# Transformer with stick-breaking attention, latent attention and product-key experts

A Trainium2 kernel in raw Bass, and a series of changes to it. Each change is traced through the code, then its result is given.

The kernel runs as a sequence of `phase` blocks; each allocates its own semaphores, gives every engine its own instruction stream, and ends with a barrier that clears those semaphores. In `stick_breaking` and `route` the engines loop over head pairs or heads with `Fori`, and each wait uses a count that grows with the loop index, with a `CREDIT` of 1 on the semaphores that a first trip would otherwise block on. `route` computes scores on the tensor engine, the scalar engine evacuates them, and the vector engine finds the best 16 through `top16`, whose dependent steps are ordered by `Chain.link`. `spread_gates` builds one-hot products in a ring of four PSUM banks; the scalar engine copies them into two alternating `out` buffers, and the sync engine stores each buffer to `gate_dram` with four DMAs. The semaphores `written0` and `written1` tell the scalar engine when each buffer may be overwritten.

## The inputs

The reference program's inputs, by name, type and shape:

~~~text
x: float32 [1, 512, 1024]
w_in: float32 [2, 1024, 1952]
g_cq: float32 [2, 256]
w_uq: float32 [2, 256, 768]
g_ckv: float32 [2, 128]
w_ukv: float32 [2, 128, 1024]
w_o: float32 [2, 1024, 1024]
ln1_g: float32 [2, 1024]
ln1_b: float32 [2, 1024]
peer_wq: float32 [2, 1024, 2048]
peer_keys: float32 [2, 8, 2, 128, 128]
peer_u: float32 [2, 16384, 1024]
peer_v: float32 [2, 16384, 1024]
ln2_g: float32 [2, 1024]
ln2_b: float32 [2, 1024]
~~~

## The kernel

This version passes the check below. Parts that the changes do not touch are left out, as marked.

~~~python
import math
from contextlib import ExitStack, contextmanager
import numpy as np
import concourse.bass as bass
from concourse import mybir
F32 = mybir.dt.float32
F32R = mybir.dt.float32r
U32 = mybir.dt.uint32
ALU = mybir.AluOpType
ACT = mybir.ActivationFunctionType
AX_X = mybir.AxisListType.X
P = 128
DEPTH = 2
S = 512
D = 1024
NT = S // P
ND = D // P
HALF = D // 2
HD = 64
PAIRS = 4
D_SB = 512
Q_RANK = 256
KV_RANK = 128
ROPE = 32
QK = HD + ROPE
LATENT0 = 3 * D_SB
LATENT = Q_RANK + KV_RANK
N_KEYS = 128
P_HEADS = 8
TOPK = 16
ALPHA = (2.0 * DEPTH) ** 0.25
LN_EPS = 1e-5
RMS_EPS = 1e-6
NEG = -3.0e38
PACK = {4: 0, 3: 512, 1: 896, 2: 1024}
PACKED = 1280
SB_AT = {s: PACK[NT - s] for s in range(NT)}
LA_AT = {t: PACK[t + 1] for t in range(NT)}
class Chain:
    def __init__(self, eng, sem, credit=0, passed=None):
        self.passed = passed
        self.eng, self.sem, self.credit, self.base, self.n = eng, sem, credit, credit, 0
    def link(self, instruction):
        instruction.then_inc(self.sem, 1)
        self.n += 1
        self.eng.wait_ge(self.sem, self.base + self.n)
    def link_plain(self, instruction):
        self.link(instruction)
        self.eng.sem_inc(self.passed, 1)
    def turn(self, i, per):
        self.base, self.n, self.per = i * per + self.credit, 0, per
    def turned(self, count):
        assert self.n == self.per, (self.n, self.per)
        self.base, self.n = count * self.per + self.credit, 0
@contextmanager
def phase(nc, names):
    with ExitStack() as ctx:
        sems = [ctx.enter_context(nc.semaphore(n)) for n in names]
        with nc.Block(no_gpsimd_drain=True) as block:
            yield (block, *sems)
        nums = sorted(s.num for s in sems)
        assert nums == list(range(nums[0], nums[0] + len(nums)))
        nc.all_engine_barrier(sems_to_clear=range(nums[0], nums[-1] + 1))
CREDIT = 1
def give_credit(block, sems):
    @block.gpsimd
    def _(pool):
        for sem in sems:
            pool.sem_inc(sem, CREDIT)
def cols(ap, start, n):
    return ap[:, start:start + n]
def make_constants(nc, c, rope_cos, rope_sin):
    with phase(nc, ["filled", "selected", "tables_in"]) as (block, filled, selected, tables_in):
        @block.gpsimd
        def _(pool):
            nc.gpsimd.memset(c.ident[:], 0.0).then_inc(filled, 1)
            nc.gpsimd.memset(c.neg_ones[:], -1.0).then_inc(filled, 1)
            nc.gpsimd.memset(c.neg_mask[:], 0.0).then_inc(filled, 1)
            nc.gpsimd.iota(c.count_keys[:], [[1, N_KEYS]], base=0, channel_multiplier=0,
                           allow_small_or_imprecise_dtypes=True)
            nc.gpsimd.iota(c.count_top[:], [[1, TOPK]], base=0, channel_multiplier=0,
                           allow_small_or_imprecise_dtypes=True)
            nc.gpsimd.memset(c.ones[:], 1.0)
            pool.wait_ge(filled, 3)
            nc.gpsimd.affine_select(out=c.ident[:], in_=c.ident[:], compare_op=ALU.not_equal, fill=1.0,
                                    base=0, pattern=[[-1, P]], channel_multiplier=1)
            nc.gpsimd.affine_select(out=c.neg_tri[:], in_=c.neg_ones[:], compare_op=ALU.is_ge, fill=0.0,
                                    base=0, pattern=[[-1, P]], channel_multiplier=1)
            nc.gpsimd.affine_select(out=c.neg_mask[:], in_=c.neg_mask[:], compare_op=ALU.is_ge, fill=NEG,
                                    base=0, pattern=[[-1, P]], channel_multiplier=1).then_inc(selected, 1)
        @block.sync
        def _(sp):
            sp.dma_start(c.cos[HD:QK, :], rope_cos).then_inc(tables_in, 16)
            sp.dma_start(c.sin[HD:QK, :], rope_sin).then_inc(tables_in, 16)
            sp.wait_ge(tables_in, 32)
def load_x(nc, c, x):
    with phase(nc, ["x_in"]) as (block, x_in):
        @block.sync
        def _(sp):
            sp.dma_start(c.x[:], x[0].rearrange("(t p) d -> p t d", p=P)).then_inc(x_in, 16)
            sp.wait_ge(x_in, 16)
def store_x(nc, c, out):
    with phase(nc, ["x_out"]) as (block, x_out):
        @block.sync
        def _(sp):
            sp.dma_start(out[0].rearrange("(t p) d -> p t d", p=P), c.x[:]).then_inc(x_out, 16)
            sp.wait_ge(x_out, 16)
# ... lines 108 to 110 left out
        def _(pe):
            for k in range(ND):
                if k >= 4:
                    pe.wait_ge(copied, k - 3)
                for t in range(NT):
                    mm = nc.tensor.transpose(c.psum[:, k % 4, t * P:(t + 1) * P],
                                             c.x[:, t, k * P:(k + 1) * P], c.ident[:])
                mm.then_inc(turned, 1)
        @block.scalar
        def _(act):
            for k in range(ND):
                act.wait_ge(turned, k + 1)
                nc.scalar.copy(c.xt[:, k, :], c.psum[:, k % 4, :]).then_inc(copied, 1)
# ... lines 124 to 126 left out
        def _(act):
            for k in range(ND):
                nc.scalar.copy(x_hi[:, k, :], c.xt[:, k, :]).then_inc(high_done, 1)
        @block.vector
        def _(dve):
            for k in range(ND):
                dve.wait_ge(high_done, k + 1)
                nc.vector.tensor_tensor(x_lo[:, k, :], c.xt[:, k, :], x_hi[:, k, :].bitcast(F32),
                                        ALU.subtract).then_inc(low_done, 1)
def latents(nc, c, m, l, w_in, g_cq, g_ckv):
    with ExitStack() as ctx:
        w = ctx.enter_context(nc.sbuf_tensor("w_lat", [P, ND, LATENT + ROPE], F32))
        w_swap = ctx.enter_context(nc.sbuf_tensor("w_lat_swap", [P, ND, ROPE], F32))
        g = ctx.enter_context(nc.sbuf_tensor("g_lat", [P, 3], F32))
        squares = ctx.enter_context(nc.sbuf_tensor("lat_squares", [P, NT, Q_RANK], F32))
        stat = ctx.enter_context(nc.sbuf_tensor("lat_stat", [P, 2, 2 * NT], F32))
        normed = ctx.enter_context(nc.sbuf_tensor("lat_normed", [P, NT, LATENT], F32))
        rot = ctx.enter_context(nc.sbuf_tensor("lat_rot", [P, S], F32))
        names = ["w_in_", "projected", "roped", "squared", "rooted", "dve_chain", "norm_done", "turned"]
        with phase(nc, names) as (block, loaded, projected, roped, squared, rooted, chain, norm_done, turned):
# ... lines 147 to 149 left out
            def _(sp):
                sp.dma_start(w[:], wl[:, :, LATENT0:]).then_inc(loaded, 16)
                sp.dma_start(w_swap[:, :, 0:ROPE // 2], wl[:, :, rope0 + ROPE // 2:]).then_inc(loaded, 16)
                sp.dma_start(w_swap[:, :, ROPE // 2:], wl[:, :, rope0:rope0 + ROPE // 2]).then_inc(loaded, 16)
                sp.dma_start(g[:, 0:2], g_cq[bass.ds(l, 1)].rearrange("o (c p) -> p (o c)", p=P),
                             allow_slow_non_contiguous=True).then_inc(loaded, 16)
                sp.dma_start(g[:, 2:3], g_ckv[bass.ds(l, 1)].rearrange("o (c p) -> p (o c)", p=P),
                             allow_slow_non_contiguous=True).then_inc(loaded, 16)
# ... lines 158 to 177 left out
            def _(act):
                for t in range(NT):
                    act.wait_ge(projected, t + 1)
                    nc.scalar.activation(squares[:, t, :], c.psum[:, t, 0:Q_RANK], ACT.Square,
                                         accum_out=stat[:, 0, t:t + 1]).then_inc(squared, 1)
                    act.wait_ge(squared, 2 * t + 1)
                    nc.scalar.activation(squares[:, t, 0:KV_RANK], c.psum[:, t, Q_RANK:LATENT], ACT.Square,
                                         accum_out=stat[:, 0, NT + t:NT + t + 1]).then_inc(squared, 1)
                act.wait_ge(chain, 2)
                nc.scalar.activation(stat[:, 0, :], stat[:, 1, :], ACT.Sqrt).then_inc(rooted, 1)
            @block.vector
            def _(dve):
# ... lines 190 to 197 left out
                for t in range(NT):
                    nc.vector.tensor_scalar(normed[:, t, 0:Q_RANK], c.psum[:, t, 0:Q_RANK],
                                            stat[:, 1, t:t + 1], None, ALU.mult)
                    nc.vector.tensor_scalar(normed[:, t, Q_RANK:], c.psum[:, t, Q_RANK:LATENT],
                                            stat[:, 1, NT + t:NT + t + 1], None, ALU.mult).then_inc(norm_done, 1)
                dve.wait_ge(roped, 2)
                nc.vector.tensor_tensor(rot[HD:QK, :], c.psum[HD:QK, 4, :], c.cos[HD:QK, :], ALU.mult)
# ... lines 205 to 211 left out
                ch.link(ins)
def stick_breaking(nc, c, m, l, w_in):
    with ExitStack() as ctx:
        def sb(name, shape):
            return ctx.enter_context(nc.sbuf_tensor(name, shape, F32))
        w = sb("sb_w", [P, 3, ND, P])
        q, k_ = sb("sb_q", [P, S]), sb("sb_k", [P, S])
        v = sb("sb_v", [P, NT, P])
        size = sb("sb_size", [P, 2, PACKED])
        soft = sb("sb_soft", [P, 2, PACKED])
        wts = sb("sb_wts", [P, 2, PACKED])
        names = ["w_here", "projected", "evacuated", "scored", "sized", "logged", "soft_done", "masked",
                 "summed", "weighed", "ready", "mixed", "stored", "act_chain", "passed"]
        with phase(nc, names) as (block, w_here, projected, evacuated, scored, sized, logged, soft_done,
                                  masked, summed, weighed, ready, mixed, stored, act_chain, passed):
            z = [c.flat[:, 1536 * e:1536 * e + PACKED] for e in range(2)]
            @block.sync
            def _(sp):
                with sp.Fori(0, PAIRS) as p:
                    sp.wait_ge(projected, p * 3 + CREDIT)
                    for n in range(3):
                        sp.dma_start(w[:, n], w_in[bass.ds(l, 1), :, bass.ds(p * P + n * D_SB, P)]
                                     .rearrange("o (c p) n -> p (o c) n", p=P)).then_inc(w_here, 16)
            @block.tensor
            def _(pe):
                with pe.Fori(0, PAIRS) as p:
                    pe.wait_ge(w_here, p * 48 + 48)
                    for n in range(2):
                        if n == 0:
                            pe.wait_ge(stored, p + CREDIT)
                        for k in range(ND):
                            mm = nc.tensor.matmul(c.psum[:, 6 + n, :], w[:, n, k, :], c.xt[:, k, :],
                                                  start=k == 0, stop=k == ND - 1)
                        mm.then_inc(projected, 1)
                    pe.wait_ge(evacuated, p * 3 + 1)
                    for t in range(NT):
                        for k in range(ND):
# ... lines 249 to 251 left out
                    mm.then_inc(projected, 1)
                    pe.wait_ge(evacuated, p * 3 + 2)
                    for e in range(2):
                        for s in (0, 1, 3, 2):
                            mm = nc.tensor.matmul(cols(z[e], SB_AT[s], S - s * P),
                                                  k_[HD * e:HD * (e + 1), s * P:(s + 1) * P],
                                                  q[HD * e:HD * (e + 1), s * P:], start=s != 3, stop=False,
                                                  skip_group_check=True)
                        mm.then_inc(scored, 1)
                    for e in range(2):
                        pe.wait_ge(masked, p * 2 + e + 1)
                        for j in range(NT):
                            for s in range(j + 1):
                                out = cols(z[e], SB_AT[s] + (j - s) * P, S - j * P)
                                mm = nc.tensor.matmul(out, (c.neg_tri if s == j else c.neg_ones)[:],
                                                      cols(soft[:, e], SB_AT[j], S - j * P),
                                                      start=False, stop=s == j, skip_group_check=True)
                        mm.then_inc(summed, 1)
                    pe.wait_ge(evacuated, p * 3 + 3)
                    for e in range(2):
                        pe.wait_ge(ready, p * 2 + e + 1)
                        for s in range(NT):
                            mm = nc.tensor.matmul(c.psum[HD * e:HD * (e + 1), 7, s * P:],
                                                  v[:, s, HD * e:HD * (e + 1)],
                                                  cols(wts[:, e], SB_AT[s], S - s * P),
                                                  start=s == 0, stop=s == NT - 1, skip_group_check=True)
                    mm.then_inc(mixed, 1)
            @block.scalar
            def _(act):
                with act.Fori(0, PAIRS) as p:
                    act.wait_ge(projected, p * 3 + 1 + CREDIT)
                    nc.scalar.mul(q[:], c.psum[:, 6, :], HD ** -0.5).then_inc(evacuated, 1)
                    act.wait_ge(projected, p * 3 + 2 + CREDIT)
                    nc.scalar.copy(k_[:], c.psum[:, 7, :]).then_inc(evacuated, 1)
                    act.wait_ge(projected, p * 3 + 3 + CREDIT)
                    nc.scalar.copy(v[:].rearrange("p t n -> p (t n)"), c.psum[:, 6, :]).then_inc(evacuated, 1)
                    for e in range(2):
                        act.wait_ge(scored, p * 2 + e + 1)
                        nc.scalar.activation(size[:, e], z[e], ACT.Abs).then_inc(sized, 1)
                        act.wait_ge(sized, p * 2 + e + 1)
                        nc.scalar.activation(size[:, e], size[:, e], ACT.Exp, scale=-1.0).then_inc(act_chain, 1)
                        act.wait_ge(act_chain, p * 2 + e + 1)
                        nc.scalar.activation(size[:, e], size[:, e], ACT.Ln, bias=c.ones[:, 0:1]).then_inc(logged, 1)
                    for e in range(2):
                        act.wait_ge(summed, p * 2 + e + 1)
                        nc.scalar.activation(wts[:, e], z[e], ACT.Exp).then_inc(weighed, 1)
                    act.wait_ge(mixed, p + 1)
                    nc.scalar.copy(m.mixed_t[:, bass.ds(p, 1), :].rearrange("p o t -> p (o t)"),
                                   c.psum[:, 7, :]).then_inc(stored, 1)
            @block.vector
            def _(dve):
                with dve.Fori(0, PAIRS) as p:
                    for e in range(2):
                        dve.wait_ge(logged, p * 2 + e + 1)
                        nc.vector.scalar_tensor_tensor(out=soft[:, e], in0=z[e], scalar=0.0, in1=size[:, e],
                                                       op0=ALU.max, op1=ALU.add).then_inc(soft_done, 1)
            @block.gpsimd
            def _(pool):
                for sem in (projected, stored):
                    pool.sem_inc(sem, CREDIT)
                with pool.Fori(0, PAIRS) as p:
                    for sem, done, tile in ((soft_done, masked, soft), (weighed, ready, wts)):
                        for e in range(2):
                            pool.wait_ge(sem, p * 2 + e + 1)
                            pool.sem_inc(passed, 1)
                            for s in range(NT):
                                diag = cols(tile[:, e], SB_AT[s], P)
                                ins = nc.gpsimd.affine_select(out=diag, in_=diag, compare_op=ALU.is_gt, fill=0.0,
                                                              base=0, pattern=[[1, P]], channel_multiplier=-1)
                            ins.then_inc(done, 1)
def latent_attention(nc, c, m, l, w_uq, w_ukv):
    with ExitStack() as ctx:
        def sb(name, shape):
            return ctx.enter_context(nc.sbuf_tensor(name, shape, F32))
        wq = sb("la_wq", [P, 2, 2, QK])
        wq_swap = sb("la_wq_swap", [P, 2, 2, ROPE])
        wkv = sb("la_wkv", [P, 2, 2, HD])
# ... lines 329 to 340 left out
        with phase(nc, names) as (block, w_here, q_made, k_made, v_made, q_out, k_out, v_out, scored, biased,
# ... lines 342 to 345 left out
            def _(sp):
                with sp.Fori(0, PAIRS) as p:
                    sp.wait_ge(v_made, p + CREDIT)
                    uq = w_uq[bass.ds(l, 1), :, bass.ds(p * 2 * QK, 2 * QK)].rearrange(
                        "o (c p) (e n) -> p (o c) e n", p=P, e=2)
                    for k in range(2):
                        sp.dma_start(wq[:, k], uq[:, k]).then_inc(w_here, 16)
                        sp.dma_start(wq_swap[:, k, :, 0:ROPE // 2], uq[:, k, :, HD + ROPE // 2:]).then_inc(w_here, 16)
                        sp.dma_start(wq_swap[:, k, :, ROPE // 2:], uq[:, k, :, HD:HD + ROPE // 2]).then_inc(w_here, 16)
                    sp.dma_start(wkv[:].rearrange("p e h n -> p (e h n)"),
                                 w_ukv[bass.ds(l, 1), :, bass.ds(p * 4 * HD, 4 * HD)]
                                 .rearrange("o p n -> p (o n)")).then_inc(w_here, 16)
            @block.tensor
            def _(pe):
                with pe.Fori(0, PAIRS) as p:
                    pe.wait_ge(w_here, p * 112 + 112)
                    pe.wait_ge(stored, p + CREDIT)
                    pe.wait_ge(turned_out, p * 2 + CREDIT)
                    for e in range(2):
                        for k in range(2):
                            nc.tensor.matmul(c.psum[0:QK, 6, :], wq[:, k, e, :], m.lat_t[:, k, :],
                                             start=k == 0, stop=k == 1)
                        for k in range(2):
                            mm = nc.tensor.matmul(c.psum[HD:QK, 7, :], wq_swap[:, k, e, :], m.lat_t[:, k, :],
                                                  start=k == 0, stop=k == 1)
                        mm.then_inc(q_made, 1)
                        mm = nc.tensor.matmul(c.psum[0:HD, 3 * e, :], wkv[:, e, 0, :], m.lat_t[:, 2, :],
                                              start=True, stop=True)
                        mm.then_inc(k_made, 1)
                        pe.wait_ge(q_out, p * 4 + 2 * e + 2)
                    for t in range(NT):
                        mm = nc.tensor.matmul(c.psum[:, 6, t * P:(t + 1) * P], m.lat_t[:, 2, t * P:(t + 1) * P],
                                              wkv[:, :, 1, :], start=True, stop=True)
                    mm.then_inc(v_made, 1)
                    for e in range(2):
                        pe.wait_ge(k_out, p * 2 + e + 1)
                        for t in (3, 2, 0, 1):
                            mm = nc.tensor.matmul(cols(sc[e], LA_AT[t], (t + 1) * P),
                                                  q[0:QK, e, t * P:(t + 1) * P], m.k_full[0:QK, e, 0:(t + 1) * P],
                                                  start=True, stop=True)
                        mm.then_inc(scored, 1)
                    for e in range(2):
                        pe.wait_ge(scaled, p * 2 + e + 1)
# ... lines 389 to 394 left out
                    for e in range(2):
                        pe.wait_ge(turned_out, p * 2 + e + 1 + CREDIT)
                        for s in range(NT):
                            mm = nc.tensor.matmul(c.psum[HD * e:HD * (e + 1), 7, s * P:],
                                                  v[:, s, HD * e:HD * (e + 1)],
                                                  cols(probs_t[:, e], SB_AT[s], S - s * P),
                                                  start=s == 0, stop=s == NT - 1, skip_group_check=True)
                    mm.then_inc(mixed, 1)
            @block.scalar
            def _(act):
                with act.Fori(0, PAIRS) as p:
                    for e in range(2):
                        act.wait_ge(q_made, p * 2 + e + 1)
                        nc.scalar.copy(q[0:HD, e, :], c.psum[0:HD, 6, :]).then_inc(q_out, 1)
                        act.wait_ge(k_made, p * 2 + e + 1)
# ... lines 410 to 470 left out
class Norm:
    def __init__(self, nc, ctx, name):
        def sb(part, shape):
            return ctx.enter_context(nc.sbuf_tensor(f"{name}_{part}", shape, F32))
        self.g, self.b = sb("g", [P, D]), sb("b", [P, D])
        self.stats, self.mv = sb("stats", [P, NT, 2, 6]), sb("mv", [P, NT, 2])
        self.var, self.root, self.rstd = sb("var", [P, NT]), sb("root", [P, NT]), sb("rstd", [P, NT])
def project_out(nc, c, m, l, w_o, ln_g, ln_b):
    with ExitStack() as ctx:
        w = ctx.enter_context(nc.sbuf_tensor("w_out", [P, ND, D], F32))
        ln = Norm(nc, ctx, "ln1")
        with phase(nc, ["w_here", "params_here", "projected", "dve_chain", "var_done", "rooted"]) as (
                block, w_here, params_here, projected, chain, ln.var_done, ln.rooted):
            @block.sync
            def _(sp):
                sp.dma_start(w[:], w_o[bass.ds(l, 1)].rearrange("o (c p) n -> p (o c) n", p=P)).then_inc(w_here, 16)
                sp.dma_start(ln.g[:], ln_g[bass.ds(l, 1)].broadcast_to([P, D])).then_inc(params_here, 16)
                sp.dma_start(ln.b[:], ln_b[bass.ds(l, 1)].broadcast_to([P, D])).then_inc(params_here, 16)
            @block.tensor
            def _(pe):
                pe.wait_ge(w_here, 16)
                for t in range(NT):
                    for h in range(2):
                        for k in range(ND):
                            mm = nc.tensor.matmul(c.psum[:, 2 * t + h, :], m.mixed_t[:, k, t * P:(t + 1) * P],
                                                  w[:, k, h * HALF:(h + 1) * HALF], start=k == 0, stop=k == ND - 1)
                        mm.then_inc(projected, 1)
            @block.vector
            def _(dve):
                ch = Chain(dve, chain)
                dve.wait_ge(params_here, 32)
                for t in range(NT):
                    for h in range(2):
                        dve.wait_ge(projected, 2 * t + h + 1)
                        half = c.x[:, t, h * HALF:(h + 1) * HALF]
                        ins = nc.vector.scalar_tensor_tensor(out=half, in0=half, scalar=ALPHA,
                                                             in1=c.psum[:, 2 * t + h, :], op0=ALU.mult, op1=ALU.add)
                    ch.link(ins)
                    layer_norm_steps(nc, dve, ch, c, ln, t, None)
            @block.scalar
            def _(act):
                for t in range(NT):
                    act.wait_ge(ln.var_done, t + 1)
                    nc.scalar.activation(ln.root[:, t:t + 1], ln.var[:, t:t + 1], ACT.Sqrt).then_inc(ln.rooted, 1)
# ... lines 515 to 520 left out
            def _(sp):
                sp.dma_start(ln.g[:], ln_g[bass.ds(l, 1)].broadcast_to([P, D])).then_inc(params_here, 16)
                sp.dma_start(ln.b[:], ln_b[bass.ds(l, 1)].broadcast_to([P, D])).then_inc(params_here, 16)
            @block.vector
            def _(dve):
                ch = Chain(dve, chain)
                dve.wait_ge(params_here, 32)
                for t in range(NT):
                    ch.link(nc.vector.scalar_tensor_tensor(out=c.x[:, t, :], in0=c.x[:, t, :], scalar=ALPHA,
                                                           in1=ffn[:, t, :], op0=ALU.mult, op1=ALU.add))
                    layer_norm_steps(nc, dve, ch, c, ln, t, None)
            @block.scalar
            def _(act):
                for t in range(NT):
                    act.wait_ge(ln.var_done, t + 1)
                    nc.scalar.activation(ln.root[:, t:t + 1], ln.var[:, t:t + 1], ACT.Sqrt).then_inc(ln.rooted, 1)
def route(nc, c, r, l, w_q, keys):
    with ExitStack() as ctx:
        def sb(name, shape, dt=F32):
            return ctx.enter_context(nc.sbuf_tensor(name, shape, dt))
# ... lines 541 to 544 left out
        score = sb("rt_score", [P, NT, 2, N_KEYS])
        score2 = sb("rt_score2", [P, NT, 2, N_KEYS])
        best = sb("rt_best", [P, NT, 2, TOPK])
        best_at = sb("rt_best_at", [P, NT, 2, TOPK], U32)
        best_key = sb("rt_best_key", [P, NT, 2, TOPK])
        cand = sb("rt_cand", [P, NT, TOPK, TOPK])
        cand2 = sb("rt_cand2", [P, NT, TOPK, TOPK])
        top = sb("rt_top", [P, NT, TOPK])
        top_at = sb("rt_top_at", [P, NT, TOPK], U32)
        part = sb("rt_part", [P, 2, NT, TOPK], U32)
        part_f = sb("rt_part_f", [P, 2, NT, TOPK])
        hit = sb("rt_hit", [P, 2, NT, TOPK, TOPK])
        names = ["w_here", "keys_turned", "q_made", "keys_out", "q_out", "scored", "score_out", "dve_chain", "passed"]
        PER = 14
        with phase(nc, names) as (block, w_here, keys_turned, q_made, keys_out, q_out, scored, score_out, chain,
                                  passed):
            give_credit(block, (q_made, keys_out, score_out, chain))
            @block.sync
            def _(sp):
                with sp.Fori(0, P_HEADS) as h:
                    sp.wait_ge(q_made, h * 2 + CREDIT)
                    sp.dma_start(w[:], w_q[bass.ds(l, 1), :, bass.ds(h * 2 * P, 2 * P)]
                                 .rearrange("o (c p) n -> p (o c) n", p=P)).then_inc(w_here, 16)
                    sp.dma_start(key[:], keys[bass.ds(l, 1), bass.ds(h, 1)]
                                 .rearrange("o h c n k -> n (o h c) k")).then_inc(w_here, 16)
            @block.tensor
            def _(pe):
                with pe.Fori(0, P_HEADS) as h:
                    pe.wait_ge(w_here, h * 32 + 32)
                    pe.wait_ge(keys_out, h + CREDIT)
                    for half in range(2):
                        mm = nc.tensor.transpose(c.psum[:, 0, half * P:(half + 1) * P], key[:, half, :], c.ident[:])
                    mm.then_inc(keys_turned, 1)
                    for half in range(2):
                        for k in range(ND):
                            mm = nc.tensor.matmul(c.psum[:, 1 + half, :], w[:, k, half * P:(half + 1) * P],
                                                  c.xt[:, k, :], start=k == 0, stop=k == ND - 1)
                        mm.then_inc(q_made, 1)
                    pe.wait_ge(keys_out, h + 1 + CREDIT)
                    pe.wait_ge(q_out, h * 2 + 2)
                    pe.wait_ge(score_out, h + CREDIT)
                    for t in range(NT):
                        for half in range(2):
                            mm = nc.tensor.matmul(c.flat[:, 2048 + (2 * t + half) * P:2048 + (2 * t + half + 1) * P],
                                                  q[:, half, t * P:(t + 1) * P], key_t[:, half, :],
                                                  start=True, stop=True)
                    mm.then_inc(scored, 1)
            @block.scalar
            def _(act):
                with act.Fori(0, P_HEADS) as h:
                    act.wait_ge(keys_turned, h + 1)
                    nc.scalar.copy(key_t[:].rearrange("p c k -> p (c k)"), c.psum[:, 0, 0:2 * P]).then_inc(keys_out, 1)
                    for half in range(2):
                        act.wait_ge(q_made, h * 2 + half + 1 + CREDIT)
                        nc.scalar.copy(q[:, half, :], c.psum[:, 1 + half, :]).then_inc(q_out, 1)
                    act.wait_ge(scored, h + 1)
                    act.wait_ge(chain, h * PER + CREDIT)
                    nc.scalar.copy(score[:].rearrange("p t c n -> p (t c n)"),
                                   c.flat[:, 2048:2048 + NT * 2 * N_KEYS]).then_inc(score_out, 1)
            @block.vector
            def _(dve):
                ch = Chain(dve, chain, CREDIT, passed)
                def top16(pairs):
                    for values, spare, out, at in pairs:
                        ins = nc.vector.max(out[:, 0:8], values)
                    ch.link_plain(ins)
                    for values, spare, out, at in pairs:
                        nc.vector.max_index(at[:, 0:8], out[:, 0:8], values)
                    for values, spare, out, at in pairs:
                        ins = nc.vector.match_replace(spare, out[:, 0:8], values, NEG)
                    ch.link_plain(ins)
                    for values, spare, out, at in pairs:
                        ins = nc.vector.max(out[:, 8:16], spare)
                    ch.link_plain(ins)
                    for values, spare, out, at in pairs:
                        ins = nc.vector.max_index(at[:, 8:16], out[:, 8:16], spare)
                    ch.link_plain(ins)
                with dve.Fori(0, P_HEADS) as h:
                    ch.turn(h, PER)
                    dve.wait_ge(score_out, h + 1 + CREDIT)
                    dve.sem_inc(passed, 1)
                    top16([(score[:, t, half, :], score2[:, t, half, :], best[:, t, half, :], best_at[:, t, half, :])
                           for t in range(NT) for half in range(2)])
                    nc.vector.tensor_copy(best_key[:], best_at[:])
                    ch.link_plain(nc.vector.tensor_tensor(
                        cand[:], best[:, :, 0, :].unsqueeze(3).broadcast_to([P, NT, TOPK, TOPK]),
                        best[:, :, 1, :].unsqueeze(2).broadcast_to([P, NT, TOPK, TOPK]), ALU.add))
                    top16([(cand[:, t].rearrange("p a b -> p (a b)"), cand2[:, t].rearrange("p a b -> p (a b)"),
                            top[:, t, :], top_at[:, t, :]) for t in range(NT)])
                    at_h = bass.ds(h, 1)
                    nc.vector.tensor_copy(r.top[:, :, at_h, :].rearrange("p t o k -> p t (o k)"), top[:])
                    nc.vector.tensor_scalar(part[:, 0], top_at[:], 4, None, ALU.logical_shift_right)
                    ch.link(nc.vector.tensor_scalar(part[:, 1], top_at[:], TOPK - 1, None, ALU.bitwise_and))
                    ch.link(nc.vector.tensor_copy(part_f[:], part[:]))
                    for half in range(2):
                        ins = nc.vector.tensor_tensor(
                            hit[:, half].rearrange("p t k a -> p (t k) a"),
# ... lines 642 to 656 left out
def gates(nc, c, r):
    with ExitStack() as ctx:
        def sb(name, shape):
            return ctx.enter_context(nc.sbuf_tensor(name, shape, F32))
# ... lines 661 to 663 left out
        with phase(nc, ["dve_chain", "exped", "turned", "evacuated"]) as (block, chain, exped, turned, evacuated):
# ... lines 665 to 667 left out
            def _(dve):
                ch = Chain(dve, chain)
                top = r.top[:].rearrange("p t h k -> p (t h) k")
                ch.link(nc.vector.tensor_tensor(ef, top, top[:, :, 0:1].broadcast_to(shape), ALU.subtract))
                dve.wait_ge(exped, 1)
                ch.link(nc.vector.tensor_reduce(total[:], ef, AX_X, ALU.add))
                ch.link(nc.vector.reciprocal(share[:], total[:]))
                ch.link(nc.vector.tensor_tensor(ef, ef, share[:].unsqueeze(2).broadcast_to(shape), ALU.mult))
            @block.scalar
            def _(act):
                act.wait_ge(chain, 1)
                nc.scalar.activation(e[:], e[:], ACT.Exp).then_inc(exped, 1)
                for n in range(3):
                    act.wait_ge(turned, n + 1)
                    nc.scalar.copy(r.turned[:, n, :], c.psum[:, n, :]).then_inc(evacuated, 1)
            @block.tensor
            def _(pe):
                for n, tile in enumerate((r.index[:, 0], r.index[:, 1], e)):
                    if n == 2:
                        pe.wait_ge(chain, 4)
                    for t in range(NT):
                        mm = nc.tensor.transpose(c.psum[:, n, t * P:(t + 1) * P],
                                                 tile[:, t].rearrange("p h k -> p (h k)"), c.ident[:])
                    mm.then_inc(turned, 1)
def spread_gates(nc, c, r, gate_dram):
    RING = 4
    GROUPS = P // 4
    BODY = RING
    with ExitStack() as ctx:
        hot_j = ctx.enter_context(nc.sbuf_tensor("sg_hot_j", [P, RING, 4, N_KEYS], F32))
        gate_i = ctx.enter_context(nc.sbuf_tensor("sg_gate_i", [P, RING, 4, N_KEYS], F32))
        out = [ctx.enter_context(nc.sbuf_tensor(f"sg_out{b}", [P, N_KEYS, P], F32)) for b in range(2)]
        names = ["made", "multiplied", "evacuated", "written0", "written1"]
        with phase(nc, names) as (block, made, multiplied, evacuated, *written):
            @block.gpsimd
            def _(pool):
                pool.sem_inc(multiplied, RING)
                pool.sem_inc(evacuated, RING)
            @block.vector
            def _(dve):
                with dve.Fori(0, NT * GROUPS // BODY) as i:
                    for g in range(BODY):
                        dve.wait_ge(multiplied, i * BODY + (g + 1))
                        for n in range(4):
                            at = bass.ds(i * (4 * BODY) + (4 * g + n), 1)
                            nc.vector.tensor_scalar(hot_j[:, g, n, :], c.count_keys[:],
                                                    r.turned[:, 1, at], None, ALU.is_equal)
                            ins = nc.vector.tensor_scalar(gate_i[:, g, n, :], c.count_keys[:],
                                                          r.turned[:, 0, at], r.turned[:, 2, at],
                                                          ALU.is_equal, ALU.mult)
                        ins.then_inc(made, 1)
            @block.tensor
            def _(pe):
                with pe.Fori(0, NT * GROUPS // BODY) as i:
                    for g in range(BODY):
                        pe.wait_ge(made, i * BODY + (g + 1))
                        pe.wait_ge(evacuated, i * BODY + (g + 1))
                        for n in range(4):
                            mm = nc.tensor.matmul(c.psum[:, g, n * P:(n + 1) * P], hot_j[:, g, n, :],
                                                  gate_i[:, g, n, :], start=True, stop=True)
                        mm.then_inc(multiplied, 1)
            @block.scalar
            def _(act):
                for t in range(NT):
                    if t >= 2:
                        act.wait_ge(written[t % 2], 64 * (t // 2))
                    with act.Fori(0, GROUPS // BODY) as i:
                        for g in range(BODY):
                            act.wait_ge(multiplied, i * BODY + (t * GROUPS + g + 1 + RING))
                            nc.scalar.copy(out[t % 2][:, :, bass.ds(i * (4 * BODY) + 4 * g, 4)],
                                           c.psum[:, g, :].rearrange("p (n i) -> p i n", n=4)).then_inc(evacuated, 1)
            @block.sync
            def _(sp):
                for t in range(NT):
                    sp.wait_ge(evacuated, (t + 1) * GROUPS + RING)
                    for q in range(4):
                        n = N_KEYS // 4
                        sp.dma_start(gate_dram[q * n:(q + 1) * n, :, t * P:(t + 1) * P].rearrange("i j t -> j i t"),
                                     out[t % 2][:, q * n:(q + 1) * n, :]).then_inc(written[t % 2], 16)
                for sem in written:
                    sp.wait_ge(sem, 64 * NT // 2)
def experts(nc, c, l, x_hi, x_lo, ffn, peer_u, peer_v, gate_dram):
    GB = 2
    BODY = 2 * GB
    TURNS = N_KEYS // BODY
    with ExitStack() as ctx:
        def sb(name, shape, dt=F32):
            return ctx.enter_context(nc.sbuf_tensor(name, shape, dt))
        u = sb("ex_u", [P, BODY, D])
        v = sb("ex_v", [P, BODY, D])
        gate = sb("ex_gate", [P, BODY, S])
        ut_hi, ut_lo = (sb(f"ex_ut_{n}", [P, 2, D], F32R) for n in ("hi", "lo"))
        v_hi, v_lo = (sb(f"ex_v_{n}", [P, 2, GB, D], F32R) for n in ("hi", "lo"))
# ... lines 761 to 767 left out
        with phase(nc, names) as (block, *sems):
# ... lines 769 to 795 left out
            def _(pe):
# ... lines 797 to 815 left out
                def add_up(i, par, part):
# ... lines 817 to 819 left out
                    for t in (2 * part, 2 * part + 1):
                        tok = slice(t * P, (t + 1) * P)
                        for h in range(2):
# ... lines 823 to 826 left out
                            for b in range(GB):
                                for m, (left, right) in enumerate(((a_hi, v_hi), (a_hi, v_lo), (a_lo, v_hi))):
                                    mm = nc.tensor.matmul(c.psum[:, 4 + n % 4, :], left[:, par, b, tok],
                                                          right[:, par, b, half], start=b + m == 0,
                                                          stop=b == GB - 1 and m == 2)
                            mm.then_inc(summed, 1)
                def turn(i, first):
                    for s, (di, par, part) in enumerate(((-1, 0, 1), (-1, 1, 0), (-1, 1, 1), (0, 0, 0))):
                        turn_u(i, s)
                        if not first or di == 0:
                            add_up(i + di, par, part)
                        hide(i, s)
# ... lines 839 to 844 left out
            def free_group(eng, i, s, first):
                if not first:
                    eng.wait_ge(summed, i * 16 + (8 * (s // GB) - 8))
            @block.scalar
            def _(act):
                def turn(i, first):
                    for s in range(BODY):
                        for h in range(2):
                            act.wait_ge(u_turned, i * (2 * BODY) + (2 * s + h + 1))
                            nc.scalar.copy(ut_hi[:, s % 2, h * HALF:(h + 1) * HALF],
                                           c.psum[:, h, :]).then_inc(u_high, 1)
                        act.wait_ge(v_here[s], i * 16 + 16)
                        free_group(act, i, s, first)
                        nc.scalar.copy(v_hi[:, s // GB, s % GB, :], v[:, s, :]).then_inc(v_high, 1)
                        act.wait_ge(hidden, i * BODY + (s + 1))
                        if not (first and s < 2):
                            act.wait_ge(gated, i * BODY + (s - 1))
                            act.wait_ge(a_high, i * BODY + (s - 1))
                        nc.scalar.activation(act_out[:, s % 2, :], c.psum[:, 2 + s % 2, :],
                                             ACT.Gelu).then_inc(gelued, 1)
                turn(0, True)
                with act.Fori(1, TURNS) as i:
                    turn(i, False)
            @block.gpsimd
            def _(pool):
                nc.gpsimd.memset(ffn[:], 0.0).then_inc(zeroed, 1)
                def turn(i, first):
                    for s in range(BODY):
                        pool.wait_ge(gate_here[s], i * 16 + 16)
                        pool.wait_ge(gelued, i * BODY + (s + 1))
                        if not (first and s < 2):
                            pool.wait_ge(a_low, i * BODY + (s - 1))
                        nc.gpsimd.tensor_tensor(a_full[:, s % 2, :], act_out[:, s % 2, :], gate[:, s, :],
                                                ALU.mult).then_inc(gated, 1)
                turn(0, True)
                with pool.Fori(1, TURNS) as i:
                    turn(i, False)
# ... lines 882 to 918 left out
def build(nc, x, w_in, g_cq, w_uq, g_ckv, w_ukv, w_o, ln1_g, ln1_b, peer_wq, peer_keys, peer_u, peer_v,
          ln2_g, ln2_b, rope_cos, rope_sin, out, gate_dram):
    with ExitStack() as whole:
        def tile(ctx, name, shape, dt=F32):
            return ctx.enter_context(nc.sbuf_tensor(name, shape, dt))
# ... lines 924 to 935 left out
        c.psum = whole.enter_context(nc.psum_tensor("banks", [P, 8, 512], F32))
# ... lines 937 to 967 left out
_INS = ["x", "w_in", "g_cq", "w_uq", "g_ckv", "w_ukv", "w_o", "ln1_g", "ln1_b", "peer_wq", "peer_keys",
# ... lines 969 to 974 left out
def kernel(**inputs):
# ... lines 976 to 982 left out
    for name, a in arrays.items():
        args.append(nc.dram_tensor(name, a.shape, mybir.dt.from_np(a.dtype), kind="ExternalInput").ap())
    args.append(nc.dram_tensor("out_0_dram", (1, S, D), F32, kind="ExternalOutput").ap())
    args.append(nc.dram_tensor("gates_dram", (N_KEYS, N_KEYS, S), F32).ap())
# ... lines 987 to 989 left out
~~~

## The check

Each version is built for the chip and then run in the instruction-level simulator with its race detector on. The run must end, and the outputs must be finite and agree with the reference within bounds. A version can fail by a data race (a PSUM bank conflict among them), a semaphore race, a deadlock, NaN or inf, wrong values, a read of memory that it has not written, or a refusal by the build. The simulator fills memory that was never written with NaN and refuses most reads of bytes that still belong to an earlier tile.

## Change 1, to the kernel above

~~~diff
--- before.py
+++ after.py
@@ -592,18 +592,18 @@
             @block.scalar
             def _(act):
                 with act.Fori(0, P_HEADS) as h:
-                    act.wait_ge(keys_turned, h + 1)
+                    act.wait_ge(keys_turned, h + 1 + CREDIT)
                     nc.scalar.copy(key_t[:].rearrange("p c k -> p (c k)"), c.psum[:, 0, 0:2 * P]).then_inc(keys_out, 1)
                     for half in range(2):
-                        act.wait_ge(q_made, h * 2 + half + 1 + CREDIT)
+                        act.wait_ge(q_made, h * 2 + half + 1 + 2)
                         nc.scalar.copy(q[:, half, :], c.psum[:, 1 + half, :]).then_inc(q_out, 1)
                     act.wait_ge(scored, h + 1)
-                    act.wait_ge(chain, h * PER + CREDIT)
+                    act.wait_ge(chain, h * PER + 2)
                     nc.scalar.copy(score[:].rearrange("p t c n -> p (t c n)"),
                                    c.flat[:, 2048:2048 + NT * 2 * N_KEYS]).then_inc(score_out, 1)
             @block.vector
             def _(dve):
-                ch = Chain(dve, chain, CREDIT, passed)
+                ch = Chain(dve, chain, PER, passed)
                 def top16(pairs):
                     for values, spare, out, at in pairs:
                         ins = nc.vector.max(out[:, 0:8], values)
~~~

The change raises the counts that the scalar engine of `route` waits for on `keys_turned`, `q_made` and `dve_chain`, and gives the vector engine's `Chain` a credit of `PER` instead of `CREDIT`. Two things are to be checked: whether `keys_turned` reaches each awaited count without needing an increment that follows that wait, and whether `dve_chain` reaches every `base + n` that `Chain.link` waits for.

`give_credit` names `q_made, keys_out, score_out, chain`, so `keys_turned` starts at 0. Its only increment is the tensor engine's `mm.then_inc(keys_turned, 1)`, once per trip. In trip 0 the scalar engine now waits for `h + 1 + CREDIT` = 2, which needs the increment of trip 1.

To leave trip 0 the tensor engine must pass `pe.wait_ge(keys_out, h + 1 + CREDIT)`, a count of 2. `keys_out` holds only its credit of 1, and the next increment is on the `nc.scalar.copy` into `key_t`, behind the scalar engine's wait. So `keys_turned` stays at 1, `keys_out` stays at 1, and each engine waits for the other.

The chain holds a second fault. In trip 0 `base` is 14, so the first `link` waits for 15 while `dve_chain` can hold 1 + 1 = 2. It is not met first: the vector engine stops earlier, at `score_out` >= 2, because the `score` copy lies behind the blocked scalar wait. The phase deadlocks in trip 0.

Verdict: it deadlocks.

Result: the version deadlocked.

~~~text
DeadlockException: Deadlock detected!
simulate(): machine quiescent with 6 timeline(s) still parked — deadlock:
  The program has branches, so an instruction said to be still to come may never run.
  Core 0: ACT is stuck at I-1427 (TensorCopy, kernel.py:596): keys_turned (Sem154) is 1 and must be >= 2. PE I-1381 (Matmult, kernel.py:576) adds 1 on each pass of its loop, and PE is stuck in that loop at I-3777.
  Core 0: SP is stuck at I-3774 (FusedRegOps, just before kernel.py:566): q_made (Sem155) is 3 and must be >= 5. PL I-1329 (EventSemaphore, just after kernel.py:63) adds 1 on each pass of its loop, and PL is stuck in that loop at I-1618; 2 more instructions would add to it.
[cut]
~~~

## Change 2, to the kernel above

~~~diff
--- before.py
+++ after.py
@@ -37,8 +37,7 @@
 SB_AT = {s: PACK[NT - s] for s in range(NT)}
 LA_AT = {t: PACK[t + 1] for t in range(NT)}
 class Chain:
-    def __init__(self, eng, sem, credit=0, passed=None):
-        self.passed = passed
+    def __init__(self, eng, sem, credit=0):
         self.eng, self.sem, self.credit, self.base, self.n = eng, sem, credit, credit, 0
     def link(self, instruction):
         instruction.then_inc(self.sem, 1)
@@ -46,7 +45,7 @@
         self.eng.wait_ge(self.sem, self.base + self.n)
     def link_plain(self, instruction):
         self.link(instruction)
-        self.eng.sem_inc(self.passed, 1)
+        self.eng.wait_ge(self.sem, 1)
     def turn(self, i, per):
         self.base, self.n, self.per = i * per + self.credit, 0, per
     def turned(self, count):
@@ -221,9 +220,9 @@
         soft = sb("sb_soft", [P, 2, PACKED])
         wts = sb("sb_wts", [P, 2, PACKED])
         names = ["w_here", "projected", "evacuated", "scored", "sized", "logged", "soft_done", "masked",
-                 "summed", "weighed", "ready", "mixed", "stored", "act_chain", "passed"]
+                 "summed", "weighed", "ready", "mixed", "stored", "act_chain"]
         with phase(nc, names) as (block, w_here, projected, evacuated, scored, sized, logged, soft_done,
-                                  masked, summed, weighed, ready, mixed, stored, act_chain, passed):
+                                  masked, summed, weighed, ready, mixed, stored, act_chain):
             z = [c.flat[:, 1536 * e:1536 * e + PACKED] for e in range(2)]
             @block.sync
             def _(sp):
@@ -313,7 +312,7 @@
                     for sem, done, tile in ((soft_done, masked, soft), (weighed, ready, wts)):
                         for e in range(2):
                             pool.wait_ge(sem, p * 2 + e + 1)
-                            pool.sem_inc(passed, 1)
+                            pool.wait_ge(sem, 1)
                             for s in range(NT):
                                 diag = cols(tile[:, e], SB_AT[s], P)
                                 ins = nc.gpsimd.affine_select(out=diag, in_=diag, compare_op=ALU.is_gt, fill=0.0,
@@ -554,10 +553,9 @@
         part = sb("rt_part", [P, 2, NT, TOPK], U32)
         part_f = sb("rt_part_f", [P, 2, NT, TOPK])
         hit = sb("rt_hit", [P, 2, NT, TOPK, TOPK])
-        names = ["w_here", "keys_turned", "q_made", "keys_out", "q_out", "scored", "score_out", "dve_chain", "passed"]
+        names = ["w_here", "keys_turned", "q_made", "keys_out", "q_out", "scored", "score_out", "dve_chain"]
         PER = 14
-        with phase(nc, names) as (block, w_here, keys_turned, q_made, keys_out, q_out, scored, score_out, chain,
-                                  passed):
+        with phase(nc, names) as (block, w_here, keys_turned, q_made, keys_out, q_out, scored, score_out, chain):
             give_credit(block, (q_made, keys_out, score_out, chain))
             @block.sync
             def _(sp):
@@ -603,7 +601,7 @@
                                    c.flat[:, 2048:2048 + NT * 2 * N_KEYS]).then_inc(score_out, 1)
             @block.vector
             def _(dve):
-                ch = Chain(dve, chain, CREDIT, passed)
+                ch = Chain(dve, chain, CREDIT)
                 def top16(pairs):
                     for values, spare, out, at in pairs:
                         ins = nc.vector.max(out[:, 0:8], values)
@@ -622,7 +620,7 @@
                 with dve.Fori(0, P_HEADS) as h:
                     ch.turn(h, PER)
                     dve.wait_ge(score_out, h + 1 + CREDIT)
-                    dve.sem_inc(passed, 1)
+                    dve.wait_ge(score_out, 1)
                     top16([(score[:, t, half, :], score2[:, t, half, :], best[:, t, half, :], best_at[:, t, half, :])
                            for t in range(NT) for half in range(2)])
                     nc.vector.tensor_copy(best_key[:], best_at[:])
@@ -697,8 +695,8 @@
         hot_j = ctx.enter_context(nc.sbuf_tensor("sg_hot_j", [P, RING, 4, N_KEYS], F32))
         gate_i = ctx.enter_context(nc.sbuf_tensor("sg_gate_i", [P, RING, 4, N_KEYS], F32))
         out = [ctx.enter_context(nc.sbuf_tensor(f"sg_out{b}", [P, N_KEYS, P], F32)) for b in range(2)]
-        names = ["made", "multiplied", "evacuated", "written0", "written1"]
-        with phase(nc, names) as (block, made, multiplied, evacuated, *written):
+        names = ["made", "multiplied", "evacuated", "written"]
+        with phase(nc, names) as (block, made, multiplied, evacuated, written):
             @block.gpsimd
             def _(pool):
                 pool.sem_inc(multiplied, RING)
@@ -730,7 +728,7 @@
             def _(act):
                 for t in range(NT):
                     if t >= 2:
-                        act.wait_ge(written[t % 2], 64 * (t // 2))
+                        act.wait_ge(written, 64 * (t - 1))
                     with act.Fori(0, GROUPS // BODY) as i:
                         for g in range(BODY):
                             act.wait_ge(multiplied, i * BODY + (t * GROUPS + g + 1 + RING))
@@ -743,9 +741,8 @@
                     for q in range(4):
                         n = N_KEYS // 4
                         sp.dma_start(gate_dram[q * n:(q + 1) * n, :, t * P:(t + 1) * P].rearrange("i j t -> j i t"),
-                                     out[t % 2][:, q * n:(q + 1) * n, :]).then_inc(written[t % 2], 16)
-                for sem in written:
-                    sp.wait_ge(sem, 64 * NT // 2)
+                                     out[t % 2][:, q * n:(q + 1) * n, :]).then_inc(written, 16)
+                sp.wait_ge(written, 64 * NT)
 def experts(nc, c, l, x_hi, x_lo, ffn, peer_u, peer_v, gate_dram):
     GB = 2
     BODY = 2 * GB
~~~

The change replaces the `passed` increments in `stick_breaking` and `route` with waits for a count of 1, and merges `written0` and `written1` into one `written`. Two things are to be checked: whether the instruction after each loop-dependent wait still builds and stays ordered without `passed`, and whether `written` at `64 * (t - 1)` proves that all stores from `out[t % 2]` have finished.

Each replaced `sem_inc` stood behind a wait on a growing count: `self.base + self.n`, `p * 2 + e + 1` or `h + 1 + CREDIT`, all at least 1. Nothing lowers these semaphores inside a phase, so the added wait for 1 is already met, and program order keeps `affine_select`, `max` and the rest behind both waits. An instruction behind a constant wait is the form of `pool.wait_ge(filled, 3)` in `make_constants`. No engine waited on `passed`, so this place holds.

In `spread_gates` the sync engine issues the four stores of t = 0 and, once `evacuated` reaches 68, the four of t = 1, with no wait on `written` between them. At t = 2 the scalar engine waits for `written` >= 64.

The Trainium skill, "DMA: Bandwidth & Descriptors", says that DMAs in flight on one semaphore fill each other's counts. Three stores of t = 0 and one of t = 1 also make 64. The wait does not tell the two apart: it races with the later increments.

Verdict: it fails with a semaphore race.

Result: the version failed with a semaphore race.

~~~text
SemaphoreRace: SP (I-2295) increments semaphore 167:written from 64 to 80 and is not ordered after Activation (I-2189)'s wait for it >= 64, which can be met by SP (I-2290) (incremented it to 16), SP (I-2291) (incremented it to 32), SP (I-2292) (incremented it to 48), SP (I-2293) (incremented it to 64) and also by SP (I-2291) (incremented it to 32), SP (I-2292) (incremented it to 48), SP (I-2293) (incremented it to 64) and this update: on hardware the wait may pass after either.
~~~

## Change 3, to the kernel above

This one passes the check and is taken as given; later changes start from it.

~~~diff
--- before.py
+++ after.py
@@ -37,16 +37,12 @@
 SB_AT = {s: PACK[NT - s] for s in range(NT)}
 LA_AT = {t: PACK[t + 1] for t in range(NT)}
 class Chain:
-    def __init__(self, eng, sem, credit=0, passed=None):
-        self.passed = passed
+    def __init__(self, eng, sem, credit=0):
         self.eng, self.sem, self.credit, self.base, self.n = eng, sem, credit, credit, 0
     def link(self, instruction):
         instruction.then_inc(self.sem, 1)
         self.n += 1
         self.eng.wait_ge(self.sem, self.base + self.n)
-    def link_plain(self, instruction):
-        self.link(instruction)
-        self.eng.sem_inc(self.passed, 1)
     def turn(self, i, per):
         self.base, self.n, self.per = i * per + self.credit, 0, per
     def turned(self, count):
@@ -221,9 +217,9 @@
         soft = sb("sb_soft", [P, 2, PACKED])
         wts = sb("sb_wts", [P, 2, PACKED])
         names = ["w_here", "projected", "evacuated", "scored", "sized", "logged", "soft_done", "masked",
-                 "summed", "weighed", "ready", "mixed", "stored", "act_chain", "passed"]
+                 "summed", "weighed", "ready", "mixed", "stored", "act_chain"]
         with phase(nc, names) as (block, w_here, projected, evacuated, scored, sized, logged, soft_done,
-                                  masked, summed, weighed, ready, mixed, stored, act_chain, passed):
+                                  masked, summed, weighed, ready, mixed, stored, act_chain):
             z = [c.flat[:, 1536 * e:1536 * e + PACKED] for e in range(2)]
             @block.sync
             def _(sp):
@@ -313,7 +309,6 @@
                     for sem, done, tile in ((soft_done, masked, soft), (weighed, ready, wts)):
                         for e in range(2):
                             pool.wait_ge(sem, p * 2 + e + 1)
-                            pool.sem_inc(passed, 1)
                             for s in range(NT):
                                 diag = cols(tile[:, e], SB_AT[s], P)
                                 ins = nc.gpsimd.affine_select(out=diag, in_=diag, compare_op=ALU.is_gt, fill=0.0,
@@ -554,10 +549,9 @@
         part = sb("rt_part", [P, 2, NT, TOPK], U32)
         part_f = sb("rt_part_f", [P, 2, NT, TOPK])
         hit = sb("rt_hit", [P, 2, NT, TOPK, TOPK])
-        names = ["w_here", "keys_turned", "q_made", "keys_out", "q_out", "scored", "score_out", "dve_chain", "passed"]
+        names = ["w_here", "keys_turned", "q_made", "keys_out", "q_out", "scored", "score_out", "dve_chain"]
         PER = 14
-        with phase(nc, names) as (block, w_here, keys_turned, q_made, keys_out, q_out, scored, score_out, chain,
-                                  passed):
+        with phase(nc, names) as (block, w_here, keys_turned, q_made, keys_out, q_out, scored, score_out, chain):
             give_credit(block, (q_made, keys_out, score_out, chain))
             @block.sync
             def _(sp):
@@ -603,30 +597,29 @@
                                    c.flat[:, 2048:2048 + NT * 2 * N_KEYS]).then_inc(score_out, 1)
             @block.vector
             def _(dve):
-                ch = Chain(dve, chain, CREDIT, passed)
+                ch = Chain(dve, chain, CREDIT)
                 def top16(pairs):
                     for values, spare, out, at in pairs:
                         ins = nc.vector.max(out[:, 0:8], values)
-                    ch.link_plain(ins)
+                    ch.link(ins)
                     for values, spare, out, at in pairs:
                         nc.vector.max_index(at[:, 0:8], out[:, 0:8], values)
                     for values, spare, out, at in pairs:
                         ins = nc.vector.match_replace(spare, out[:, 0:8], values, NEG)
-                    ch.link_plain(ins)
+                    ch.link(ins)
                     for values, spare, out, at in pairs:
                         ins = nc.vector.max(out[:, 8:16], spare)
-                    ch.link_plain(ins)
+                    ch.link(ins)
                     for values, spare, out, at in pairs:
                         ins = nc.vector.max_index(at[:, 8:16], out[:, 8:16], spare)
-                    ch.link_plain(ins)
+                    ch.link(ins)
                 with dve.Fori(0, P_HEADS) as h:
                     ch.turn(h, PER)
                     dve.wait_ge(score_out, h + 1 + CREDIT)
-                    dve.sem_inc(passed, 1)
                     top16([(score[:, t, half, :], score2[:, t, half, :], best[:, t, half, :], best_at[:, t, half, :])
                            for t in range(NT) for half in range(2)])
                     nc.vector.tensor_copy(best_key[:], best_at[:])
-                    ch.link_plain(nc.vector.tensor_tensor(
+                    ch.link(nc.vector.tensor_tensor(
                         cand[:], best[:, :, 0, :].unsqueeze(3).broadcast_to([P, NT, TOPK, TOPK]),
                         best[:, :, 1, :].unsqueeze(2).broadcast_to([P, NT, TOPK, TOPK]), ALU.add))
                     top16([(cand[:, t].rearrange("p a b -> p (a b)"), cand2[:, t].rearrange("p a b -> p (a b)"),
~~~

## Change 4, on top of change 3

~~~diff
--- before.py
+++ after.py
@@ -217,9 +217,9 @@
         soft = sb("sb_soft", [P, 2, PACKED])
         wts = sb("sb_wts", [P, 2, PACKED])
         names = ["w_here", "projected", "evacuated", "scored", "sized", "logged", "soft_done", "masked",
-                 "summed", "weighed", "ready", "mixed", "stored", "act_chain"]
+                 "summed", "weighed", "ready", "mixed", "stored", "act_chain", "passed"]
         with phase(nc, names) as (block, w_here, projected, evacuated, scored, sized, logged, soft_done,
-                                  masked, summed, weighed, ready, mixed, stored, act_chain):
+                                  masked, summed, weighed, ready, mixed, stored, act_chain, passed):
             z = [c.flat[:, 1536 * e:1536 * e + PACKED] for e in range(2)]
             @block.sync
             def _(sp):
@@ -309,6 +309,7 @@
                     for sem, done, tile in ((soft_done, masked, soft), (weighed, ready, wts)):
                         for e in range(2):
                             pool.wait_ge(sem, p * 2 + e + 1)
+                            pool.sem_inc(passed, 1)
                             for s in range(NT):
                                 diag = cols(tile[:, e], SB_AT[s], P)
                                 ins = nc.gpsimd.affine_select(out=diag, in_=diag, compare_op=ALU.is_gt, fill=0.0,
@@ -690,8 +691,8 @@
         hot_j = ctx.enter_context(nc.sbuf_tensor("sg_hot_j", [P, RING, 4, N_KEYS], F32))
         gate_i = ctx.enter_context(nc.sbuf_tensor("sg_gate_i", [P, RING, 4, N_KEYS], F32))
         out = [ctx.enter_context(nc.sbuf_tensor(f"sg_out{b}", [P, N_KEYS, P], F32)) for b in range(2)]
-        names = ["made", "multiplied", "evacuated", "written0", "written1"]
-        with phase(nc, names) as (block, made, multiplied, evacuated, *written):
+        names = ["made", "multiplied", "evacuated", "written"]
+        with phase(nc, names) as (block, made, multiplied, evacuated, written):
             @block.gpsimd
             def _(pool):
                 pool.sem_inc(multiplied, RING)
@@ -723,7 +724,7 @@
             def _(act):
                 for t in range(NT):
                     if t >= 2:
-                        act.wait_ge(written[t % 2], 64 * (t // 2))
+                        act.wait_ge(written, 64 * (t - 1))
                     with act.Fori(0, GROUPS // BODY) as i:
                         for g in range(BODY):
                             act.wait_ge(multiplied, i * BODY + (t * GROUPS + g + 1 + RING))
@@ -736,9 +737,8 @@
                     for q in range(4):
                         n = N_KEYS // 4
                         sp.dma_start(gate_dram[q * n:(q + 1) * n, :, t * P:(t + 1) * P].rearrange("i j t -> j i t"),
-                                     out[t % 2][:, q * n:(q + 1) * n, :]).then_inc(written[t % 2], 16)
-                for sem in written:
-                    sp.wait_ge(sem, 64 * NT // 2)
+                                     out[t % 2][:, q * n:(q + 1) * n, :]).then_inc(written, 16)
+                sp.wait_ge(written, 64 * NT)
 def experts(nc, c, l, x_hi, x_lo, ffn, peer_u, peer_v, gate_dram):
     GB = 2
     BODY = 2 * GB
~~~

The change restores the `passed` increment before the Pool masking in `stick_breaking`, and replaces `written0` and `written1` in `spread_gates` with a single `written`. Two things are to be checked: whether `passed`, which no engine waits on, is incremented and cleared without disturbing the phase, and whether `written` at `64 * (t - 1)` proves that all four stores from `out[t % 2]` have finished before it is overwritten.

The Pool adds 1 to `passed` after each of four waits per trip, so 16 over `PAIRS` = 4 trips. No line waits on it, so it blocks no engine. It stands last in the 15 names of `stick_breaking`, matched by 15 targets, and `phase` clears the whole range from `nums[0]` to `nums[-1]` after the block. The `affine_select` still follows its wait on `soft_done` or `weighed`. This place holds.

In `spread_gates` all stores now add 16 to one `written`. The sync engine's only waits between groups of stores are on `evacuated`: 36 before t = 0, 68 before t = 1. Eight stores can be in flight when the scalar engine reaches t = 2 and waits for 64.

By the Trainium skill, "DMA: Bandwidth & Descriptors", a store over 128 partitions counts 1 from each of 16 engines that finish independently. Fifteen engines done with t = 0 give 60; four of them done with the first store of t = 1 give 64. The sixteenth can still be reading `out[0]`, so the wait does not protect the buffer, and it races with t = 1's increments.

Verdict: it fails with a semaphore race.

Result: the version failed with a semaphore race.

~~~text
SemaphoreRace: SP (I-2285) increments semaphore 168:written from 64 to 80 and is not ordered after Activation (I-2179)'s wait for it >= 64, which can be met by SP (I-2280) (incremented it to 16), SP (I-2281) (incremented it to 32), SP (I-2282) (incremented it to 48), SP (I-2283) (incremented it to 64) and also by SP (I-2281) (incremented it to 32), SP (I-2282) (incremented it to 48), SP (I-2283) (incremented it to 64) and this update: on hardware the wait may pass after either.
~~~
